# A change to a kernel

A Trainium2 kernel in raw Bass. Each change is traced through the code before it is run; then its result is given, and at the end why.

## The inputs

From the reference program:

~~~python
D_MODEL = 1024
BATCH = 1
SEQ = 256
DEPTH = 1
GRID_W = 64
CTX_LEN = 256
FNET_DIM = 512
FNET_GROUPS = 4
FNET_GROUP_DIM = FNET_DIM // FNET_GROUPS
HG_DIM = 512
HG_HEADS = 4
HG_HEAD_DIM = HG_DIM // HG_HEADS
HG_CHUNK = 16
D_FF = 2816
CONV_K = 3
N_MOD = 6
EPS = 1e-6
OFF_FNET = 0
OFF_Q = OFF_FNET + FNET_DIM
OFF_FF = OFF_Q + HG_DIM
OFF_FB = OFF_FF + HG_DIM
OFF_I = OFF_FB + HG_DIM
OFF_G = OFF_I + HG_DIM
OFF_GA = OFF_G + HG_DIM
OFF_GB = OFF_GA + D_MODEL
IN_DIM = OFF_GB + D_MODEL
N_MEM = 256
MIX_WIDTH = D_MODEL
POOL_WIDTH = MIX_WIDTH // 2
POOL_GROUPS = 4
POOL_GROUP_DIM = POOL_WIDTH // POOL_GROUPS
POOL_WINDOWS = (2, 4, 8, 16)
GLA_VALUE_WIDTH = MIX_WIDTH - POOL_WIDTH
GLA_KEY_WIDTH = GLA_VALUE_WIDTH // 2
GLA_HEADS = 4
GLA_DK = GLA_KEY_WIDTH // GLA_HEADS
GLA_DV = GLA_VALUE_WIDTH // GLA_HEADS
GLA_GATE_RANK = 16
GLA_GATE_NORMALIZER = 16.0
GLA_CHUNK = 64
OFF_Q_2 = POOL_WIDTH
OFF_K = OFF_Q_2 + GLA_KEY_WIDTH
OFF_V = OFF_K + GLA_KEY_WIDTH
def setup_inputs(seed=0):
    out = dict(first_inputs(seed))
    for name, value in second_inputs(seed + 1).items():
        if name != "x":
            out[name + "_2"] = value
    return out
def setup_inputs(seed=0):
    import zlib
    import numpy as np
    out = dict(_drawn_inputs(seed))
    spreads = {}
    factors = {'ctx': 3.802,
     'c_ctx': 3.253,
     'hg_lb': 8.0,
     'hg_onorm_g': 3.762,
     'ffn_conv_b': 7.614,
     'gk_b_2': 3.334,
     'gla_norm_w_2': 2.92,
     'norm_xattn_w_2': 8.0,
     'norm_mem_w_2': 6.968,
     'ffn_conv_b_2': 45.449,
     'norm_ffn_w_2': 8.0}
    for name, (base, spread) in spreads.items():
        noise = np.random.default_rng([zlib.crc32(name.encode()), seed]).standard_normal(out[name].shape)
        drawn = base * np.exp(spread * noise) if base else spread * noise
        out[name] = jnp.asarray(drawn.astype(out[name].dtype))
    for name, factor in factors.items():
        out[name] = (out[name] * factor).astype(out[name].dtype)
    return out
~~~

## The kernel

This version passes the check below. Parts that the changes do not touch are left out, as marked.

~~~python
import itertools
import numpy as np
import concourse.bass as bass
from concourse import mybir
from contextlib import ExitStack
F32 = mybir.dt.float32
F32R = mybir.dt.float32r
U8 = mybir.dt.uint8
ALU = mybir.AluOpType
ACT = mybir.ActivationFunctionType
AX = mybir.AxisListType.X
KT = 8
L = 256
NFF = 22
RAW = 4
HL = 4
MEM0 = 16512
EPS = 1e-6
# ... lines 19 to 25 stand in the diff
    VOFF[_n] = _at
    _at += _w
NVEC = _at
KTILES = {"wk": 8, "wv": 8, "w_in_t": 8, "w_in": 8, "w_a": 4, "w_b": 4, "w_out": 8, "up": 8, "down": 8, "w_in2": 8,
          "w_in2_t": 8, "w_out2": 8, "wq": 8, "wo": 8, "up2": 8, "down2": 8}
IN_Q, IN_FF, IN_G, IN_GA = 4, 8, 20, 24
DLAG = 3
GRING = 4
MEM_ORDER = [3, 4, 5, 6, 7, 0, 1, 2]
# ... lines 35 to 40 left out
for _h in range(1, 4):
    ATT += [("turned", _h - 1), ("scores", _h), ("mix", _h - 1)]
ATT += [("turned", 3), ("mix", 3)]
RESIDUALS = ("w_out", "down", "w_out2", "wo")
# ... lines 45 to 51 stand in the diff
      "g0": (20, 24), "g1": (24, 28), "w_out2": (28, 30), "wo": (30, 32), "y0": (32, 33), "y1": (33, 34)}
def behind(f, i):
# ... lines 54 to 56 left out
def chunk_list():
# ... lines 58 to 60 left out
    def two(name, n):
        one(name, 2 * n)
        one(name, 2 * n + 1)
    def ffn(up, down, beside=()):
# ... lines 65 to 118 left out
def ch(name, n, k0=0):
    return INDEX[name, n, k0]
LAST_IN = ("w_in", IN_GA + 15)
def low_by():
    out = []
    for j, (name, n, _, _) in enumerate(CHUNKS):
        if name == "up" and n in (0, 1, NFF):
            out.append("dve")
        elif (name == "up2" and n in (0, 1, NFF)) or (name, n) == ("down2", NFF - 2):
            out.append("dve")
        elif name in ("up", "down", "up2", "down2") or (name == "wk" and n in (4, 5)) or (name == "wv" and n < 2):
# ... lines 130 to 135 stand in the diff
            out.append("pool" if j % 3 == 0 else "dve")
        elif name in ("w_a", "w_b") or (name == "w_out" and n == 0):
            out.append("pool")
# ... lines 139 to 143 left out
class Signal:
    def __init__(self, sem, events, step=1):
        self.sem, self.order, self.n = sem, list(events), 0
        self.at = {e: step * (i + 1) for i, e in enumerate(self.order)}
    def up(self, event):
        assert self.order[self.n] == event, (event, self.order[self.n])
        self.n += 1
        return self.sem
# ... lines 152 to 154 left out
    def up(self):
        self.n += 1
        return self.sem
# ... lines 158 to 160 left out
    def wait_ge(self, signal, event):
        if signal is None:
            return
        value = event if isinstance(signal, Steps) else signal.at[event]
        if self.passed.get(id(signal), 0) < value:
            self.e.wait_ge(signal.sem, value)
            self.passed[id(signal)] = value
class Ring:
    def __init__(self, n):
        self.until, self.n, self.slot = [(None, None)] * n, 0, {}
    def take(self, key, signal, event):
        assert key not in self.slot, key
        i = self.n % len(self.until)
        self.n += 1
        free, self.until[i] = self.until[i], (signal, event)
        self.slot[key] = i
        return i, free
# ... lines 178 to 180 left out
def program(nc, D):
    with ExitStack() as ctx:
        M = {}
        def put(name, kb, shape, dt=F32):
            M[name] = nc.alloc_sbuf_tensor_at(name, shape, dt, offset=MEM0 + int(kb * 1024))
# ... lines 186 to 189 left out
        put("cst", 5.75, [128, 4])
        put("rc", 5.78125, [128, 48])
# ... lines 192 to 200 stand in the diff
        put("ada_kT", 20, [128, 2, 1024])
        put("cb", 28, [128, 1024])
        put("ada_vM", 32, [128, 1024])
        put("mod", 11.125, [128, 48, 2])
# ... lines 205 to 211 left out
        put("raw", 36, [128, RAW, 1024])
        put("whi", 52, [128, HL, 1024], F32R)
        put("wlo", 68, [128, HL, 1024], F32R)
        put("sq", 84, [128, 2, 512])
# ... lines 216 to 225 stand in the diff
        put("hcl", Z + 16, [128, 8, 512], F32R)
        put("memT", Z + 36, [128, 8, L])
# ... lines 228 to 292 left out
        psum = ctx.enter_context(nc.psum_tensor("bank", [128, 8, 512], F32))
        banks = [psum[:, i, :] for i in range(8)]
        def signal(name, events=(0,), step=1):
            return Signal(ctx.enter_context(nc.semaphore(f"s_{name}")), events, step)
        def landed(name, events=(0,)):
            return signal(f"l_{name}", events, 16)
# ... lines 299 to 316 stand in the diff
            score = signal("score", SCAN)
            heads = signal("heads", [(f, n) for f in range(2) for n in range(2)])
            dft_mm = signal("dft_mm", [("tok", g) for g in range(4)] + [("dim", g) for g in range(4)])
            gate_low = signal("gate_low")
            spread = signal("spread", ("x", "h0", "h1", "w_out", "rsd", "rs1", "g0", "g1", "mem", "w_out2", "wo"))
            pair = signal("pair", PAIRS)
# ... lines 323 to 329 stand in the diff
            by_row = signal("by_row", ("x", "rsd", "w_out2", "wo"))
            scaled_ctx = signal("scaled_ctx", range(KT))
            hch = signal("hch", range(KT))
            sgf = signal("sgf", range(8))
# ... lines 334 to 347 left out
            half = signal("half", [(i, v) for i in range(NFF) for v in range(2)])
# ... lines 349 to 352 left out
            xh = signal("xh", [(name, j) for name in AHEAD for j in range(8)])
# ... lines 354 to 360 left out
            soft = signal("soft", range(4))
            PT = signal("PT", range(4))
# ... lines 363 to 373 stand in the diff
            kc = signal("kc", range(2))
            qx = signal("qx", range(4))
# ... lines 376 to 395 left out
            xl = signal("xl", [(name, j) for name in AHEAD for j in range(8)])
# ... lines 397 to 410 left out
            z2 = signal("z2", range(NFF))
            y = signal("y", range(4))
# ... lines 413 to 420 stand in the diff
            zero = signal("zero", ("ones", 0))
        own_dve = Steps(ctx.enter_context(nc.semaphore("s_own_dve")))
        vec, ident, ones, cst, xT = M["vec"], M["ident"], M["ones"], M["cst"], M["xT"]
        raw, whi, wlo = M["raw"], M["whi"], M["wlo"]
        lin_ring, aux_ring = Ring(4), Ring(4)
        def col(name, i=0, n=1):
            return vec[:, VOFF[name] + i:VOFF[name] + i + n]
        def lin_bank(key):
            return banks[lin_ring.slot[key]]
        def aux_bank(key):
            return banks[4 + aux_ring.slot[key]]
# ... lines 432 to 434 left out
        def lo(j):
            return (S.lo_dve if LOW_BY[j] == "dve" else S.lo_pool), j
# ... lines 437 to 475 left out
        def last_chunk(kind, n):
            if kind == "fnet":
# ... lines 478 to 494 stand in the diff
            ht_free[key] = ht_ring.take(key, signal, event)[1]
        def mem_user(k):
# ... lines 497 to 524 left out
        def pe(e):
            w = Engine(e)
            def weights(c):
                return tuple(x[:, c % HL, :].rearrange("p (k n) -> p k n", k=8) for x in (whi, wlo))
            def lin(name, n, ps, x, free=(None, None), beside=None, late=False):
                c = ch(name, n)
                wh, wl = weights(c)
                xh, xl, high, high_event, low, low_event = x
# ... lines 533 to 549 left out
            def lins(columns, x, lag):
                xh, xl, high, high_event, low, low_event = x
                cs = [ch(name, n) for name, n, _, _ in columns]
                for c, (_, _, _, free) in zip(cs, columns):
                    w.wait_ge(*free)
                    w.wait_ge(S.hi, c)
                for k in range(KT + lag):
                    if k < KT:
                        w.wait_ge(high, high_event(k))
                        for c, (_, _, ps, _) in zip(cs, columns):
                            e.matmul(ps, weights(c)[0][:, k, :], xh(k), start=k == 0, stop=False)
                        w.wait_ge(low, low_event(k))
                        for c, (_, _, ps, _) in zip(cs, columns):
                            e.matmul(ps, weights(c)[0][:, k, :], xl(k), start=False, stop=False)
                    if k >= lag:
                        for c, (_, _, ps, _) in zip(cs, columns):
                            w.wait_ge(*lo(c))
                            t = e.matmul(ps, weights(c)[1][:, k - lag, :], xh(k - lag), start=False,
                                         stop=k - lag == KT - 1)
                            if k - lag == KT - 1:
                                t.then_inc(S.chunk.up(c))
            def lin_parts(columns, x, cut, between=None, one_bank=False):
                xh, xl, high, high_event, low, low_event = x
                for part in (range(cut), range(cut, KT)):
                    for name, n, ps, free in columns:
# ... lines 575 to 578 left out
                        for k in part:
                            first = k == 0 and (n == columns[0][1] or not one_bank)
# ... lines 581 to 591 left out
            def lin_tok(name, n, outs, x, frees):
                xh, xl, high, high_event, low, low_event = x
# ... lines 594 to 615 left out
            def lin_rows(name, chunks, last, outs, x, frees, ready):
                xh, xl, high, high_event, low, low_event = x
                for n in chunks:
# ... lines 619 to 637 left out
                    t.then_inc(S.chunk.up(c))
            def means(key, src, n, signal, event, until, by=0):
                slot, free = aux_ring.take(key, *until)
                w.wait_ge(*free)
                w.wait_ge(S.const, "ones")
                w.wait_ge(signal, event)
                for i in range(n):
                    t = e.matmul(banks[4 + slot][:, i:i + 1], src[:, i * 128:i * 128 + 128], ones[:, by:by + 1],
                                 start=True, stop=True)
                t.then_inc(S.total.up(key))
            def spread(key, bank):
                w.wait_ge(S.inv, key)
                for i in range(rc(key).shape[1]):
                    t = e.transpose(bank[:, i * 128:i * 128 + 128], rc(key)[:, i:i + 1].broadcast_to((128, 128)),
                                    ident[:, :])
                t.then_inc(S.spread.up(key))
            hc_all = (lambda k: M["hch"][:, k, :], lambda k: M["hcl"][:, k, :],
# ... lines 655 to 657 left out
            mn = (lambda k: M["mnh"][:, k, :], lambda k: M["mnl"][:, k, :],
                  S.memx, lambda k: ("hi", k), S.mnl, lambda k: k)
            def of(hi, lo, high, high_event, low, low_event):
                return (lambda k: M[hi][:, k, :], lambda k: M[lo][:, k, :], high, high_event, low, low_event)
# ... lines 662 to 713 stand in the diff
            lin_rows("w_in_t", range(4, 8), 7, [banks[s] for s, _ in slots], hc_all, [f for _, f in slots],
                     [("V", m) for m in range(3)])
            for h in range(4):
                slot, free = lin_ring.take(("q", h), S.qx, h)
# ... lines 718 to 833 left out
            def residual(name, x, turns=0, cut=KT - 1, between=None):
                columns = []
# ... lines 836 to 895 left out
            def slab(f, down, k):
# ... lines 897 to 901 left out
                for j in range(8):
                    if k == 0 and j % 2 == 0:
                        _, free = aux_ring.take(("down", f, j // 2), S.xnew, (down, j + 1))
# ... lines 905 to 972 left out
            for n in (16, 4, 5, 6):
                ring, first = (aux_ring, 4) if n in (16, 4) else (lin_ring, 0)
# ... lines 975 to 1108 left out
        def act(e):
            w = Engine(e)
            at = [0]
            def splits(upto):
                for j in range(at[0], min(upto, NCH)):
                    name, n, k0, k1 = CHUNKS[j]
                    w.wait_ge(S.w[j % RAW], j)
                    if j >= HL:
                        w.wait_ge(S.chunk, j - HL)
                    e.activation(whi[:, j % HL, 0:(k1 - k0) * 128], raw[:, j % RAW, 0:(k1 - k0) * 128],
                                 ACT.Copy).then_inc(S.hi.up(j))
                    at[0] = j + 1
            def root(key, mean, eps=0):
                e.activation(rc(key), mean, ACT.Sqrt, bias=cst[:, eps:eps + 1]).then_inc(S.root.up(key))
            def by_row(key, out, bank):
                w.wait_ge(S.spread, key)
                e.activation(out, bank, ACT.Copy).then_inc(S.by_row.up(key))
            def sqrt_next():
                e.activation(cst[:, 2:3], cst[:, 1:2], ACT.Sqrt)
# ... lines 1128 to 1137 left out
            def mem_step(k):
                memT, first = M["memT"], k == MEM_ORDER[0]
# ... lines 1140 to 1147 left out
                ht = sq_at(("mem", k))[:, 0:L]
                e.activation(ht, memT[:, k, :], ACT.Copy,
                             scale=col("norm_mem_w_2", k)).then_inc(S.memx.up(("scaled", k)))
                w.wait_ge(S.memx, ("scaled", k))
                e.activation(M["mnh"][:, k, :], ht, ACT.Copy).then_inc(S.memx.up(("hi", k)))
            def mem_key(j):
                splits(ch("wk", j) + HL)
                w.wait_ge(S.chunk, ch("wk", j))
                w.wait_ge(S.ada, 47)
                e.activation(M["kT"][:, j, :], lin_bank(("wk", j))[:, 0:L], ACT.Copy).then_inc(S.kT.up(j))
            def mem_value(n):
                splits(ch("wv", 2 * n) + HL)
                splits(ch("wv", 2 * n + 1) + HL)
                w.wait_ge(S.chunk, ch("wv", 2 * n + 1))
                w.wait_ge(S.inv, "mem")
                for m in range(2):
# ... lines 1164 to 1203 stand in the diff
                w.wait_ge(S.chunk, c)
                w.wait_ge(*sq_free["ff", j])
                e.activation(sq_at(("ff", j)), lin_bank(("ff", j))[:, :], ACT.Sigmoid).then_inc(S.sgf.up(j))
            for n in range(4, 8):
                splits(ch("w_in_t", n) + HL)
            for m in range(4):
                w.wait_ge(*((S.tokens, ("V", m)) if m < 3 else (S.chunk, ch("w_in_t", 7))))
                e.activation(M["V"][:, m, :], lin_bank(("V", m))[:, :], ACT.Copy).then_inc(S.V.up(m))
            for h in range(4):
                c = ch("w_in", IN_Q + h)
                splits(c + HL)
                w.wait_ge(S.chunk, c)
                w.wait_ge(*sq_free["q", h])
                e.activation(sq_at(("q", h))[:, 0:L], lin_bank(("q", h))[:, 0:L], ACT.Sigmoid).then_inc(S.sg.up(("q", h)))
            for d in range(2):
                for s in range(2):
                    w.wait_ge(S.keyT, 2 * d + s)
                    e.activation(M["kcT"][:, d, s, :, :], heads_of(aux_bank(("kcT", d, s))[:, :]),
                                 ACT.Copy).then_inc(S.kcT.up(2 * d + s))
            for d in range(2):
                w.wait_ge(S.state, d)
                e.activation(M["S0"][:, d, :, :], heads_of(aux_bank(("S0", d))[:, :]), ACT.Copy).then_inc(S.S0.up(d))
# ... lines 1226 to 1312 left out
            def residual(name):
                if name != "down":
                    splits(ch(name, 0) + HL)
                for j in range(8):
# ... lines 1317 to 1321 left out
                    if name in AHEAD:
# ... lines 1323 to 1326 left out
                        e.activation(M["h2h"][:, j, :], xT[:, j, :], ACT.Copy,
                                     scale=gain_of(name)(j)).then_inc(S.xh.up((name, j)))
# ... lines 1329 to 1420 left out
            for m in range(2):
                w.wait_ge(*((S.chunk, ch("w_in2_t", 3)) if m else (S.tokens, "V2")))
                e.activation(M["V2"][:, m, :], lin_bank(("V2", m))[:, :], ACT.Copy,
                             scale=rc("rsd")[:, m:m + 1]).then_inc(S.V2.up(m))
# ... lines 1425 to 1484 left out
            for b in range(4):
                w.wait_ge(*((S.summed, (1, b)) if b < 3 else (S.chunk, ch("down2", NFF - 1))))
# ... lines 1487 to 1495 left out
        def dve(e):
            w = Engine(e)
            def own():
                return own_dve.up()
            def tt(out, a, b, op):
                return e.tensor_tensor(out, a, b, op)
            def stt(out, a, s, b, o1, o2):
                return e.scalar_tensor_tensor(out=out, in0=a, scalar=s, in1=b, op0=o1, op1=o2)
            at = [0]
            def los(upto):
                for j in range(at[0], min(upto, NCH)):
                    if LOW_BY[j] == "dve":
                        w.wait_ge(S.hi, j)
                        low_half(e, j).then_inc(S.lo_dve.up(j))
                    at[0] = j + 1
# ... lines 1511 to 1527 stand in the diff
                acc = M["ssum"][:, 0, 0:n]
                w.wait_ge(S.sqr, (name, j))
                if j > 1:
                    w.wait_ge(S.sums, (name, j - 1))
                tt(acc, acc, sq_at((name, j))[:, 0:n], ALU.add).then_inc(S.sums.up((name, j)))
            lbs = M["lbs"]
            e.memset(ones[:, 1:2], 1.0 / 128)
            e.memset(ones[:, 0:1], 1.0 / 1024).then_inc(S.const.up("ones"))
            e.memset(cst[:, 0:1], EPS)
            e.memset(cst[:, 3:4], EPS * EPS)
            e.memset(cst[:, 1:2], 1.0).then_inc(S.const.up("cst"))
# ... lines 1539 to 1576 stand in the diff
            e.reciprocal(lbs[:, 0:4], lbs[:, 0:4]).then_inc(own())
            w.wait_ge(own_dve, own_dve.n)
            tt(lbs[:, 12:16], lbs[:, 4:8], lbs[:, 0:4], ALU.mult).then_inc(own())
            w.wait_ge(own_dve, own_dve.n)
            e.tensor_scalar(lbs[:, 16:20], lbs[:, 12:16], -1.0, 1.0, ALU.mult, ALU.add).then_inc(S.lb.up("lb"))
            f, kk, qx, Q2 = M["f"], M["kk"], M["qx"], M["Q2"]
            w.wait_ge(S.hcl, 7)
            for j in range(8):
                d, h = j // 4, j % 4
                w.wait_ge(S.sgf, j)
                w.wait_ge(S.lb, "lb")
                e.tensor_scalar(f[:, :, d, h, :], sq_at(("ff", j)).rearrange("p (w t) -> p w t", w=2),
                                lbs[:, 16 + h:17 + h], lbs[:, 12 + h:13 + h], ALU.mult,
                                ALU.add).then_inc(S.fk.up(("f", j)))
                w.wait_ge(S.fk, ("f", j))
                e.tensor_scalar(kk[:, :, d, h, :], f[:, :, d, h, :], -1.0, 1.0, ALU.mult,
                                ALU.add).then_inc(S.fk.up(("k", j)))
# ... lines 1594 to 1596 left out
            e.memset(suf[:, 1, :, 0:1], 1.0).then_inc(own())
            w.wait_ge(own_dve, own_dve.n)
# ... lines 1599 to 1602 left out
            t.then_inc(own())
            w.wait_ge(own_dve, own_dve.n)
# ... lines 1605 to 1769 left out
            def ffn(f, up):
                others = TAPS1 if f else TAPS2
                for i in range(NFF):
# ... lines 1773 to 1782 left out
                    last = {}
# ... lines 1784 to 1945 left out
            for g in range(4):
                ht = ht_at(("pooled", g))
# ... lines 1948 to 1966 left out
            for h in range(4):
                buf = (zb, az)[h // 2][:, (h % 2) * L:(h % 2) * L + L]
# ... lines 1969 to 2016 left out
            w.wait_ge(S.by_row, "wo")
            ffn(1, "up2")
            for m in range(2):
                part = M["ysum"][:, 2 * m:2 * m + 1]
                w.wait_ge(S.ysq, 2 * m)
                e.tensor_scalar(part, part, 1.0 / 1024, EPS, ALU.mult, ALU.add).then_inc(S.ys.up(m))
# ... lines 2023 to 2029 left out
        def pool(e):
            w = Engine(e)
            at = [0]
            def los(upto):
                for j in range(at[0], min(upto, NCH)):
                    if LOW_BY[j] == "pool":
# ... lines 2036 to 2049 stand in the diff
            w.wait_ge(S.msk, 0)
            e.tensor_copy(M["mask"][:, :], M["maskf"][:, :]).then_inc(S.mask.up(0))
            los(ch(*LAST_IN) + HL + 1)
            def mem_low(k):
                if k != MEM_ORDER[0]:
# ... lines 2055 to 2059 left out
                    e.tensor_tensor(acc, acc, sq_at(("memsq", k))[:, 0:L], ALU.add).then_inc(S.summ.up(k))
                w.wait_ge(S.memx, ("hi", k))
                e.tensor_tensor(M["mnl"][:, k, :], sq_at(("mem", k))[:, 0:L], M["mnh"][:, k, :].bitcast(F32),
                                ALU.subtract).then_inc(S.mnl.up(k))
# ... lines 2064 to 2070 left out
            w.wait_ge(S.xh, ("down", 7))
# ... lines 2072 to 2077 left out
        def sync(e):
            w = Engine(e)
            at = [0]
            def loads(upto):
                for j in range(at[0], min(upto, NCH)):
                    name, n, k0, k1 = CHUNKS[j]
                    if j >= RAW:
                        w.wait_ge(*lo(j - RAW))
                    e.dma_start(raw[:, j % RAW, 0:(k1 - k0) * 128],
                                D[name][n, :, k0 * 128:k1 * 128]).then_inc(S.w[j % RAW].up(j), 16)
                    at[0] = j + 1
# ... lines 2089 to 2096 stand in the diff
                e.dma_start(M["ctxT"][:, s, :], D["ctxT"][:, s, :]).then_inc(S.ctx[i].up(0), 16)
            e.dma_start(vec[:, 0:NVEC1], D["vec"][:, 0:NVEC1]).then_inc(S.vec.up(0), 16)
# ... lines 2099 to 2115 stand in the diff
            steps = iter(range(16, 48))
            def ada_next():
                j = next(steps)
                if j + 3 < 48:
                    w.wait_ge(S.ada, j)
# ... lines 2121 to 2138 left out
            e.dma_start(M["memT"][:, :, :], D["memT"]).then_inc(S.mem.up(0), 16)
# ... lines 2140 to 2143 left out
            w.wait_ge(S.xh, ("down", 7))
# ... lines 2145 to 2158 left out
        def _(e):
            pe(e)
        @block.scalar
        def _(e):
            act(e)
        @block.vector
        def _(e):
            dve(e)
        @block.gpsimd
        def _(e):
            pool(e)
        @block.sync
        def _(e):
            sync(e)
def constants():
# ... lines 2174 to 2178 left out
    scale = 1.0 / np.sqrt(L * 128.0)
# ... lines 2180 to 2192 left out
def kernel(**inputs):
# ... lines 2194 to 2201 left out
    def blocks_t(a):
        nt = a.shape[1] // 256
        return np.ascontiguousarray(
            a.reshape(2, 4, 128, nt, 256).transpose(3, 0, 2, 1, 4).reshape(2 * nt, 128, 1024))
    def blocks_512(a):
        nt = a.shape[1] // 512
# ... lines 2208 to 2213 stand in the diff
        if name == "ffn_conv_w_2":
            return a.reshape(3, 44, 128).transpose(2, 1, 0).reshape(128, 132)
        return a.reshape(n, 128).T
    w2 = x["w_in_2"][0]
    w_in2 = np.concatenate([w2[:, 0:1536], w2[:, 1552:2064], w2[:, 1536:1552],
                            np.zeros((1024, 112), np.float32)], axis=1)
    arrays = {
        "vec": np.ascontiguousarray(np.concatenate([columns(n, w) for n, w in VEC], axis=1)),
        "xT": tokens(x["x"]), "ctxT": tokens(x["ctx"]), "memT": tokens(x["mem_2"]),
# ... lines 2223 to 2230 stand in the diff
        "w_a": blocks(x["w_a"][0]), "w_b": blocks(x["w_b"][0]), "w_out": blocks(x["w_out"][0]),
        "up": blocks(x["ffn_up"][0]), "down": np.ascontiguousarray(x["ffn_down"][0].reshape(NFF, 128, 1024)), "w_in2": blocks(w_in2),
        "w_out2": blocks(x["w_out_2"][0]), "wq": blocks(x["xattn_wq_2"][0]), "wo": blocks(x["xattn_wo_2"][0]),
        "up2": blocks(x["ffn_w_up_2"][0]), "down2": np.ascontiguousarray(x["ffn_w_down_2"][0].reshape(NFF, 128, 1024)),
# ... lines 2235 to 2238 left out
    D = {n: nc.dram_tensor(f"in_{n}", a.shape, mybir.dt.from_np(a.dtype), kind="ExternalInput").ap()
         for n, a in arrays.items()}
    D["out"] = nc.dram_tensor("out_y", (2, 128, 1024), F32, kind="ExternalOutput").ap()
# ... lines 2242 to 2245 left out
~~~

## The check

Each version is built for the chip and then run in the instruction-level simulator with its race detector on. The run must end, and the outputs must be finite and agree with the reference within bounds. A version can fail by a data race, a semaphore race, a deadlock, NaN or inf, wrong values, a read of memory that it has not written, or a refusal by the build. The simulator fills memory that was never written with NaN and refuses most reads of bytes that still belong to an earlier tile.

## Change 1, to the kernel above

~~~diff
--- before.py
+++ after.py
@@ -19,7 +19,7 @@
 VEC = [("c", 8), ("c_ctx", 8), ("ada_b", 48), ("norm1_g", 8), ("norm2_g", 8), ("final_g", 8),
        ("norm_mix_w_2", 8), ("norm_xattn_w_2", 8), ("norm_mem_w_2", 8), ("norm_ffn_w_2", 8),
        ("norm_final_w_2", 8), ("hg_onorm_g", 4), ("gla_norm_w_2", 1), ("hg_lb", 8), ("pool_scale_2", 4),
-       ("gk_b_2", 2), ("ffn_conv_b", 44), ("ffn_conv_b_2", 44), ("ffn_conv_w", 396), ("ffn_conv_w_2", 132)]
+       ("gk_b_2", 2), ("sel", 2), ("ffn_conv_b", 44), ("ffn_conv_b_2", 44), ("ffn_conv_w", 396), ("ffn_conv_w_2", 132)]
 VOFF = {}
 _at = 0
 for _n, _w in VEC:
@@ -45,7 +45,8 @@
 AHEAD = ("down", "w_out2", "wo")
 FTILES = [(f, t) for f in range(2) for t in range(2 * NFF)]
 FPAIRS = [(f, i) for f in range(2) for i in range(NFF)]
-ADA_OF = [[j] + ([j + 6] if j < 2 else []) for j in range(6)] + [list(range(16 + j, 48, 3)) for j in range(3)]
+ADA_OF = [list(range(16 + j, 48, 3)) for j in range(3)]
+TOGETHER = 4
 NVEC1 = VOFF["ffn_conv_b"]
 NORMS = ("x", "h0", "h1", "w_out", "mem", "rsd", "rs1", "g0", "g1", "w_out2", "wo", "y0", "y1")
 RC = {"x": (0, 4), "h0": (4, 8), "h1": (8, 12), "w_out": (12, 14), "mem": (14, 16), "rsd": (16, 18), "rs1": (18, 20),
@@ -130,6 +131,8 @@
             out.append("pool")
         elif (name, n) == ("w_in2", 16):
             out.append("pool")
+        elif j < TOGETHER:
+            out.append("dve")
         elif j <= ch("w_in", IN_Q + 3):
             out.append("pool")
         elif j <= ch(*LAST_IN):
@@ -192,9 +195,9 @@
         put("dft", 6, [128, 1280])
         put("ssum", 6, [128, 2, 512])
         put("fgm", 11.09375, [128, 8])
-        put("cs", 11, [128, 8, 2])
+        put("ab1", 11, [128, 8])
         put("sqs", 94 + 16, [128, 8, 512])
-        put("crow", 94, [1, 2, 1024])
+        put("crow", 94, [1, 1024])
         put("xr", 94, [128, 8, 512])
         put("rsx", 92, [128, 512])
         put("msum", 92, [128, L])
@@ -216,10 +219,9 @@
         put("ht", 88, [128, 2, 512])
         Z = 94
         put("maskf", Z + 100, [128, 1280])
-        put("ada_buf", Z + 48, [128, 6, 1024])
-        put("ada_sc", Z + 76, [128, 8, 1024])
-        put("junk", Z + 32, [128, 1024])
-        put("arow", Z + 108, [2, 1024])
+        put("ada_sc", Z + 44, [128, 8, 8, 256])
+        put("arow", Z + 108, [128, 2, 256])
+        put("cs", Z + 110, [128, 8, 32])
         put("hr", Z + 32, [128, 2, 512])
         put("xg", Z, [128, 8, L])
         put("hch", Z, [128, 8, 512], F32R)
@@ -299,18 +301,20 @@
         class S:
             vec, conv, ident, msk, dft, mem = (landed(n) for n in ("vec", "conv", "ident", "msk", "dft", "mem"))
             poolw, gkw, invc = (landed(n) for n in ("poolw", "gkw", "invc"))
-            crow = landed("crow", ("c", "ctx"))
+            crow = landed("crow")
             sc = [landed(f"sc{k}") for k in range(KT)]
             x = [landed(f"x{i}") for i in range(2)]
             ctx = [landed(f"ctx{i}") for i in range(2)]
-            ada_in = [landed(f"ada{s}", ADA_OF[s]) for s in range(9)]
+            ada_in = [landed(f"ada{s}", ADA_OF[s]) for s in range(3)]
             w = [landed(f"w{s}", range(s, NCH, RAW)) for s in range(RAW)]
             out = landed("out", range(4))
             fw = landed("fw")
             chunk = signal("chunk", range(NCH))
             summed = signal("summed", [(0, j) for j in (1, 3, 5)] + [(1, b) for b in range(3)])
             total = signal("total", ("x", "h0", "h1", "w_out", "mem", "down", "g0", "g1", "w_out2", "wo"))
-            rows = signal("rows", ("cb", "cbx", "rows", "turned"))
+            rows = signal("rows", ("cb",))
+            mod_rows = signal("mod_rows", range(KT))
+            turned = signal("turned", range(KT))
             tokens = signal("tokens", [("V", m) for m in range(3)] + ["fnet", "V2"])
             keyT = signal("keyT", range(4))
             state = signal("state", range(2))
@@ -323,7 +327,8 @@
             mixed = signal("mixed", range(4))
             att = signal("att", ATT)
             hi = signal("hi", range(NCH))
-            rowc = signal("rowc", ("crow", "cs", "cb", "arow0"))
+            rowc = signal("rowc", ("crow", "cs", "cb"))
+            arow = signal("arow", range(KT))
             sqx = signal("sqx", range(8))
             lbe = signal("lbe")
             root = signal("root", NORMS)
@@ -363,11 +368,14 @@
             oh = signal("oh", range(4))
             const = signal("const", ("ones", "cst", "fgm"))
             lb = signal("lb", ("less", "lb"))
-            ada = signal("ada", list(range(8)) + list(range(16, 48)))
+            ada = signal("ada", range(16, 48))
+            modk = signal("modk", range(KT))
+            xr0 = signal("xr0")
+            ab1 = signal("ab1")
+            ssx = signal("ssx", range(1, 8))
             both = signal("both")
             inv = signal("inv", NORMS)
-            mod = signal("mod", ("amul", "amul2"))
-            arow1 = signal("arow1")
+            mod = signal("mod", ("amul2",))
             scaled = signal("scaled", range(KT))
             hcl = signal("hcl", range(KT))
             fk = signal("fk", [(v, j) for j in range(8) for v in ("f", "k")])
@@ -413,8 +421,8 @@
             ys = signal("ys", range(2))
             lo_dve = signal("lo_dve", [j for j in range(NCH) if LOW_BY[j] == "dve"])
             lo_pool = signal("lo_pool", [j for j in range(NCH) if LOW_BY[j] == "pool"])
-            ssx = signal("ssx", range(1, 8))
-            xr = signal("xr", range(KT))
+            xr = signal("xr", range(1, KT))
+            cs0 = signal("cs0")
             mask = signal("mask")
             summ = signal("summ", MEM_ORDER[1:])
             mnl = signal("mnl", MEM_ORDER)
@@ -478,17 +486,16 @@
                 return ch("w_in_t", 2 * n + 1)
             return ch("w_in", (IN_G if kind == "g" else IN_GA) + n)
         def ada_at(j):
-            s = next(s for s in range(9) if j in ADA_OF[s])
-            if s < 6:
-                return s, M["ada_buf"][:, s, :]
-            return s, M["ada_kT"][:, s - 6, :] if s < 8 else M["ada_vM"][:, :]
+            s = (j - 16) % 3
+            return s, M["ada_kT"][:, s, :] if s < 2 else M["ada_vM"][:, :]
         def ht_bank(k):
-            return aux_bank(("ht", k))
-        def row_of(who):
-            first = 4 if who else 2
-            return psum[:, first:first + 2, :].rearrange("p a b -> p (a b)")
+            return M["ht"][:, k % 2, :]
+        def mod_row(k):
+            return banks[5][:, 0:256]
+        def turned_at(k):
+            return banks[6 + k % 2][:, 0:4]
+        c_rows = psum[:, 2:4, :].rearrange("p a b -> p (a b)")
         sq_ring, ht_ring, sq_free, ht_free = Ring(2), Ring(2), {}, {}
-        ht_bank_free = {}
         def sq_user(key, signal, event):
             sq_free[key] = sq_ring.take(key, signal, event)[1]
         def ht_user(key, signal, event):
@@ -662,52 +669,85 @@
             def ahead(name):
                 return of("h2h", "h2l", S.xh, lambda k: (name, k), S.xl, lambda k: (name, k))
             one_row = cst[0:1, 1:2].broadcast_to((1, 128))
-            rows = []
-            for h in range(2):
-                slot, _ = lin_ring.take(("rows", h), *((S.arow1, 0) if h else (S.rowc, "arow0")))
-                rows.append(banks[slot])
-            for who, ring, first in ((0, lin_ring, 0), (1, aux_ring, 4)):
-                w.wait_ge(S.const, "cst")
-                w.wait_ge(S.rowc, "crow")
-                for half in range(2):
-                    slot, _ = ring.take(("row", who, half), S.ada, 7)
-                    t = e.matmul(banks[first + slot], one_row, M["crow"][:, who, half * 512:half * 512 + 512], start=True,
-                                 stop=True)
-                t.then_inc(S.rows.up(("cb", "cbx")[who]))
-            w.wait_ge(S.rowc, "cs")
+            w.wait_ge(S.const, "cst")
+            w.wait_ge(S.rowc, "crow")
+            for half in range(2):
+                t = e.matmul(banks[2 + half], one_row, M["crow"][:, half * 512:half * 512 + 512], start=True, stop=True)
+                lin_ring.until[2 + half] = (S.rowc, "cb")
+            t.then_inc(S.rows.up("cb"))
             def keep_busy(n):
                 for _ in range(n):
-                    e.matmul(banks[3], ident[:, :], M["rsx"][:, :], start=True, stop=True)
-            for k in range(KT):
-                if k == 3:
-                    means("x", M["sqs"][:, 0, :], 4, S.ssx, 7, (S.by_row, "x"))
-                if k == 4:
-                    w.wait_ge(S.ident, 0)
-                    spread("x", aux_bank("x"))
+                    e.matmul(banks[7], ident[:, :], M["sqs"][:, 7, :], start=True, stop=True)
+            def mod_rows(k):
                 w.wait_ge(S.sc[k], 0)
-                for h in range(2):
-                    t = e.matmul(rows[h][0:2, :], M["cs"][:, k, :], M["ada_sc"][:, k, h * 512:h * 512 + 512],
-                                 start=k == 0, stop=k == KT - 1)
-            t.then_inc(S.rows.up("rows"))
-            w.wait_ge(S.by_row, "x")
-            w.wait_ge(S.ada, 7)
+                if k:
+                    w.wait_ge(S.arow, k - 1)
+                for kb in range(KT):
+                    g = 32 * (kb % 4)
+                    t = e.matmul(mod_row(k)[g:g + 32, :], M["cs"][:, kb, :], M["ada_sc"][:, k, kb, :], start=kb < 4,
+                                 stop=kb >= 4, tile_position=(0, g))
+                t.then_inc(S.mod_rows.up(k))
+            def turn_rows(k):
+                w.wait_ge(S.arow, k)
+                if k > 1:
+                    w.wait_ge(S.modk, k - 2)
+                for v in range(2):
+                    t = e.matmul(turned_at(k)[:, 2 * v:2 * v + 2], M["arow"][:, k % 2, v * 128:v * 128 + 128],
+                                 col("sel", 0, 2), start=True, stop=True)
+                t.then_inc(S.turned.up(k))
+            columns = []
+            for j in range(TOGETHER):
+                slot, free = lin_ring.take(("ff", j), S.sgf, j)
+                columns.append((ch("w_in", IN_FF + j), banks[slot][:, :], free))
+            xh, xl, high, high_event, low, low_event = hc_all
+            def step(k, which):
+                first, last = k == 0, k == KT - 1
+                for c, ps, free in (columns[j] for j in which):
+                    if first:
+                        w.wait_ge(*free)
+                        w.wait_ge(S.hi, c)
+                    w.wait_ge(high, high_event(k))
+                    e.matmul(ps, weights(c)[0][:, k, :], xh(k), start=first, stop=False)
+                for c, ps, _ in (columns[j] for j in which):
+                    w.wait_ge(*lo(c))
+                    e.matmul(ps, weights(c)[1][:, k, :], xh(k), start=False, stop=False)
+                for c, ps, _ in (columns[j] for j in which):
+                    w.wait_ge(low, low_event(k))
+                    t = e.matmul(ps, weights(c)[0][:, k, :], xl(k), start=False, stop=last)
+                    if last:
+                        t.then_inc(S.chunk.up(c))
+            w.wait_ge(S.ident, 0)
+            w.wait_ge(S.sqx, 7)
+            means("x", M["sqs"][:, 0, :], 4, S.ssx, 7, (S.by_row, "x"))
             keep_busy(1)
-            slot, _ = aux_ring.take("turned", S.mod, "amul")
-            w.wait_ge(S.rowc, "arow0")
-            w.wait_ge(S.arow1, 0)
-            for j in range(8):
-                t = e.transpose(banks[4 + slot][:, 2 * j:2 * j + 2], M["arow"][:, j * 128:j * 128 + 128],
-                                ident[0:2, 0:2])
-            t.then_inc(S.rows.up("turned"))
-            keep_busy(2)
-            for k in range(KT):
-                ht_bank_free[k] = aux_ring.take(("ht", k), S.hcl, k)[1]
-            columns = []
-            for j in range(2):
-                slot, free = lin_ring.take(("ff", j), S.sgf, j)
-                columns.append(("w_in", IN_FF + j, banks[slot][:, :], free))
-            lins(columns, hc_all, 2)
-            for j in range(2, 8):
+            w.wait_ge(S.rowc, "cs")
+            mod_rows(0)
+            spread("x", aux_bank("x"))
+            turn_rows(0)
+            keep_busy(1)
+            mod_rows(1)
+            step(0, (0, 1))
+            turn_rows(1)
+            step(0, (2,))
+            step(1, (0, 1))
+            mod_rows(2)
+            step(0, (3,))
+            turn_rows(2)
+            step(1, (2, 3))
+            mod_rows(3)
+            for k in range(2, KT - 2):
+                step(k, (0, 1))
+                turn_rows(k + 1)
+                if k + 2 < KT:
+                    mod_rows(k + 2)
+                step(k, (2, 3))
+            turn_rows(KT - 1)
+            for j in range(TOGETHER):
+                for k in (KT - 2, KT - 1):
+                    step(k, (j,))
+            for i in range(4):
+                aux_ring.until[i] = (S.hcl, KT - 1)
+            for j in range(TOGETHER, 8):
                 slot, free = lin_ring.take(("ff", j), S.sgf, j)
                 lin("w_in", IN_FF + j, banks[slot][:, :], hc_all, free)
             slots = [lin_ring.take(("V", m), S.V, m) for m in range(4)]
@@ -1164,40 +1204,55 @@
                     e.activation(M["vM"][:, m, n * 256:n * 256 + 256], lin_bank(("wv", n))[:, m * 256:m * 256 + 256],
                                  ACT.Copy, scale=rc("mem")[:, m:m + 1]).then_inc(S.vM.up((n, m)))
             cs, lbs, crow = M["cs"], M["lbs"], M["crow"]
-            e.dma_start(crow[:, 0, :], D["c_row"]).then_inc(S.crow.up("c"), 16)
-            e.dma_start(crow[:, 1, :], D["cc_row"]).then_inc(S.crow.up("ctx"), 16)
-            w.wait_ge(S.crow, "ctx")
-            e.activation(crow[:, :, :], crow[:, :, :], ACT.Silu).then_inc(S.rowc.up("crow"))
+            e.dma_start(crow[:, :], D["c_row"]).then_inc(S.crow.up(0), 16)
+            w.wait_ge(S.crow, 0)
+            e.activation(crow[:, :], crow[:, :], ACT.Silu).then_inc(S.rowc.up("crow"))
             w.wait_ge(S.vec, 0)
+            w.wait_ge(S.cs0, 0)
             e.activation(cs[:, :, 0], col("c", 0, 8), ACT.Silu)
             e.activation(cs[:, :, 1], col("c_ctx", 0, 8), ACT.Silu).then_inc(S.rowc.up("cs"))
+            w.wait_ge(S.lb, "less")
+            e.activation(lbs[:, 4:12], lbs[:, 4:12], ACT.Exp).then_inc(S.lbe.up(0))
+            w.wait_ge(S.const, "cst")
+            sqrt_next()
             for i in range(8):
                 w.wait_ge(S.x[i // 4], 0)
                 w.wait_ge(S.ctx[i // 4], 0)
                 e.activation(M["sqs"][:, i, :].rearrange("p (v t) -> p v t", v=2), M["xc"][:, :, i, :],
                              ACT.Square).then_inc(S.sqx.up(i))
-                if i == 3:
-                    w.wait_ge(S.rows, "cb")
-                    e.activation(M["cb"][:, :], row_of(0), ACT.Copy).then_inc(S.rowc.up("cb"))
-            w.wait_ge(S.const, "cst")
-            sqrt_next()
+            w.wait_ge(S.rows, "cb")
+            e.activation(M["cb"][:, :], c_rows, ACT.Copy).then_inc(S.rowc.up("cb"))
+            splits(1)
             w.wait_ge(S.total, "x")
             root("x", aux_bank("x")[:, 0:4])
-            by_row("x", M["rsx"][:, :], aux_bank("x"))
-            w.wait_ge(S.lb, "less")
-            e.activation(lbs[:, 4:12], lbs[:, 4:12], ACT.Exp).then_inc(S.lbe.up(0))
-            w.wait_ge(S.rows, "rows")
-            e.activation(M["arow"][:, 0:512], lin_bank(("rows", 0))[0:2, :], ACT.Copy).then_inc(S.rowc.up("arow0"))
-            splits(2)
-            for k in range(KT):
-                w.wait_ge(S.scaled, k)
+            def row(k):
+                w.wait_ge(S.mod_rows, k)
+                if k > 1:
+                    w.wait_ge(S.turned, k - 2)
+                e.activation(M["arow"][:, k % 2, :], mod_row(k), ACT.Copy).then_inc(S.arow.up(k))
+            def operand(k):
+                w.wait_ge(S.modk, k)
+                w.wait_ge(*((S.xr, k) if k else (S.xr0, 0)))
+                if k > 1:
+                    w.wait_ge(S.hcl, k - 2)
                 e.activation(ht_bank(k)[:, L:2 * L], M["xr"][:, k, L:2 * L], ACT.Identity, scale=M["amul"][:, k, 1:2],
                              bias=M["mod"][:, k, 1:2]).then_inc(S.scaled_ctx.up(k))
                 w.wait_ge(S.scaled_ctx, k)
+                w.wait_ge(S.scaled, k)
                 e.activation(M["hch"][:, k, :], ht_bank(k), ACT.Copy).then_inc(S.hch.up(k))
-                if k == 4:
-                    splits(3)
+            row(0)
+            by_row("x", M["rsx"][:, :], aux_bank("x"))
+            splits(2)
+            operand(0)
+            row(1)
+            splits(3)
+            operand(1)
             splits(4)
+            row(2)
+            for k in range(2, KT):
+                operand(k)
+                if k + 1 < KT:
+                    row(k + 1)
             for j in range(8):
                 c = ch("w_in", IN_FF + j)
                 splits(c + HL)
@@ -1511,17 +1566,15 @@
             def inverse(key):
                 w.wait_ge(S.root, key)
                 e.reciprocal(rc(key), rc(key)).then_inc(S.inv.up(key))
-            cb, junk, mod, amul = (M[n] for n in ("cb", "junk", "mod", "amul"))
-            def ada_sum(j, who, out, row):
-                slot, buf = ada_at(j)
-                w.wait_ge(S.ada_in[slot], j)
-                return e.tensor_tensor_reduce(buf if out is None else out, buf, row, 1.0, col("ada_b", j), ALU.mult,
-                                              ALU.add, mod[:, j, who:who + 1])
+            cb, mod, amul = (M[n] for n in ("cb", "mod", "amul"))
             steps = itertools.count(16)
             def ada_step():
                 j = next(steps)
                 w.wait_ge(S.rowc, "cb")
-                ada_sum(j, 0, None, cb[:, :]).then_inc(S.ada.up(j))
+                slot, buf = ada_at(j)
+                w.wait_ge(S.ada_in[slot], j)
+                e.tensor_tensor_reduce(buf, buf, cb[:, :], 1.0, col("ada_b", j), ALU.mult, ALU.add,
+                                       mod[:, j, 0:1]).then_inc(S.ada.up(j))
             def add_squares(name, j, n=L):
                 if j == 0:
                     return
@@ -1539,38 +1592,51 @@
             a0, a1 = col("hg_lb", 0, 4), col("hg_lb", 4, 4)
             w.wait_ge(S.vec, 0)
             tt(lbs[:, 0:4], a0, a1, ALU.max).then_inc(own())
+            e.tensor_scalar(M["ab1"][:, :], col("ada_b", 8, 8), 1.0, None, ALU.add).then_inc(S.ab1.up(0))
             w.wait_ge(own_dve, own_dve.n)
             tt(lbs[:, 4:8], a0, lbs[:, 0:4], ALU.subtract)
             tt(lbs[:, 8:12], a1, lbs[:, 0:4], ALU.subtract).then_inc(S.lb.up("less"))
-            two = (128, 8, 2)
-            for j in range(KT):
-                w.wait_ge(S.rowc, "cb")
-                ada_sum(j, 0, junk[:, :], row_of(0)).then_inc(own())
-                w.wait_ge(S.rows, "cbx")
-                w.wait_ge(own_dve, own_dve.n)
-                ada_sum(j, 1, None, row_of(1)).then_inc(S.ada.up(j))
-                if j == 3:
-                    inverse("x")
-            w.wait_ge(S.rows, "rows")
-            e.tensor_copy(M["arow"][:, 512:1024], lin_bank(("rows", 1))[0:2, :]).then_inc(S.arow1.up(0))
-            w.wait_ge(S.rows, "turned")
-            turned = aux_bank("turned")[:, 0:16].rearrange("p (j w) -> p j w", w=2)
-            tt(turned, turned, col("ada_b", 8, 8).unsqueeze(2).broadcast_to(two), ALU.add).then_inc(own())
-            w.wait_ge(own_dve, own_dve.n)
-            stt(amul[:, :, :], turned, 1.0, col("norm1_g", 0, 8).unsqueeze(2).broadcast_to(two), ALU.add,
-                ALU.mult).then_inc(S.mod.up("amul"))
-            w.wait_ge(S.ada, 7)
-            w.wait_ge(S.mod, "amul")
-            for k in range(KT + 2):
-                if k < KT:
-                    w.wait_ge(*ht_bank_free[k])
-                    w.wait_ge(S.xr, k)
-                    e.tensor_scalar(ht_bank(k)[:, 0:L], M["xr"][:, k, 0:L], amul[:, k, 0:1], mod[:, k, 0:1], ALU.mult,
-                                    ALU.add).then_inc(S.scaled.up(k))
-                if k >= 2:
-                    w.wait_ge(S.hch, k - 2)
-                    tt(M["hcl"][:, k - 2, :], ht_bank(k - 2), M["hch"][:, k - 2, :].bitcast(F32),
-                       ALU.subtract).then_inc(S.hcl.up(k - 2))
+            ssx = M["sqs"][:, 0, :]
+            for i in range(1, 8):
+                w.wait_ge(S.sqx, i)
+                if i > 1:
+                    w.wait_ge(S.ssx, i - 1)
+                tt(ssx, ssx, M["sqs"][:, i, :], ALU.add).then_inc(S.ssx.up(i))
+            inverse("x")
+            def modulation(k):
+                t = turned_at(k)
+                w.wait_ge(S.turned, k)
+                w.wait_ge(S.ab1, 0)
+                e.tensor_scalar(mod[:, k, :], t[:, 0:2], col("ada_b", k), None, ALU.add)
+                e.tensor_scalar(amul[:, k, :], t[:, 2:4], M["ab1"][:, k:k + 1], col("norm1_g", k), ALU.add,
+                                ALU.mult).then_inc(S.modk.up(k))
+            def scaled(k):
+                w.wait_ge(S.modk, k)
+                w.wait_ge(*((S.xr, k) if k else (S.xr0, 0)))
+                if k > 1:
+                    w.wait_ge(S.hcl, k - 2)
+                e.tensor_scalar(ht_bank(k)[:, 0:L], M["xr"][:, k, 0:L], amul[:, k, 0:1], mod[:, k, 0:1], ALU.mult,
+                                ALU.add).then_inc(S.scaled.up(k))
+            def operand_low(k):
+                w.wait_ge(S.hch, k)
+                tt(M["hcl"][:, k, :], ht_bank(k), M["hch"][:, k, :].bitcast(F32), ALU.subtract).then_inc(S.hcl.up(k))
+            los(1)
+            modulation(0)
+            w.wait_ge(S.by_row, "x")
+            tt(M["xr"][:, 0, :].rearrange("p (v t) -> p v t", v=2), M["xc"][:, :, 0, :],
+               M["rsx"][:, :].rearrange("p (v t) -> p v t", v=2), ALU.mult).then_inc(S.xr0.up(0))
+            scaled(0)
+            los(2)
+            operand_low(0)
+            modulation(1)
+            scaled(1)
+            los(3)
+            operand_low(1)
+            los(4)
+            for k in range(2, KT):
+                modulation(k)
+                scaled(k)
+                operand_low(k)
             w.wait_ge(S.lbe, 0)
             tt(lbs[:, 0:4], lbs[:, 4:8], lbs[:, 8:12], ALU.add).then_inc(own())
             w.wait_ge(own_dve, own_dve.n)
@@ -2036,14 +2102,9 @@
                         w.wait_ge(S.hi, j)
                         low_half(e, j).then_inc(S.lo_pool.up(j))
                     at[0] = j + 1
-            ssx = M["sqs"][:, 0, :]
-            for i in range(1, 8):
-                w.wait_ge(S.sqx, i)
-                if i > 1:
-                    w.wait_ge(S.ssx, i - 1)
-                e.tensor_tensor(ssx, ssx, M["sqs"][:, i, :], ALU.add).then_inc(S.ssx.up(i))
+            e.memset(M["cs"][:, :, :], 0.0).then_inc(S.cs0.up(0))
             w.wait_ge(S.by_row, "x")
-            for k in range(KT):
+            for k in range(1, KT):
                 e.tensor_tensor(M["xr"][:, k, :].rearrange("p (v t) -> p v t", v=2), M["xc"][:, :, k, :],
                                 M["rsx"][:, :].rearrange("p (v t) -> p v t", v=2), ALU.mult).then_inc(S.xr.up(k))
             los(ch("w_in", IN_FF + 4) + HL)
@@ -2089,8 +2150,8 @@
             def ada(j):
                 slot, buf = ada_at(j)
                 e.dma_start(buf, D["adaT"][j, :, :]).then_inc(S.ada_in[slot].up(j), 16)
-            def scale(k):
-                e.dma_start(M["ada_sc"][:, k, :], D["ada"][k, :, :]).then_inc(S.sc[k].up(0), 16)
+            def modulation(k):
+                e.dma_start(M["ada_sc"][:, k, :, :], D["ada"][k, :, :, :]).then_inc(S.sc[k].up(0), 16)
             def tokens(i):
                 s = slice(4 * i, 4 * i + 4)
                 e.dma_start(xT[:, s, :], D["xT"][:, s, :]).then_inc(S.x[i].up(0), 16)
@@ -2099,17 +2160,20 @@
             tokens(0)
             tokens(1)
             e.dma_start(ident[:, :], D["ident"]).then_inc(S.ident.up(0), 16)
-            for j in range(8):
-                if j > 5:
-                    w.wait_ge(S.ada, j - 6)
-                ada(j)
-                scale(j)
-            loads(RAW)
+            loads(1)
+            modulation(0)
+            loads(2)
+            modulation(1)
+            loads(4)
+            for k in range(2, KT):
+                modulation(k)
+            loads(RAW + 2)
+            w.wait_ge(S.xr0, 0)
             w.wait_ge(S.xr, KT - 1)
             for j in (16, 17, 18):
                 ada(j)
             loads(HL + RAW)
-            w.wait_ge(S.rows, "rows")
+            w.wait_ge(S.mod_rows, KT - 1)
             e.dma_start(M["maskf"][:, :], D["mask"]).then_inc(S.msk.up(0), 16)
             e.dma_start(M["dft"][:, :], D["dft"]).then_inc(S.dft.up(0), 16)
             e.dma_start(vec[:, NVEC1:NVEC], D["vec"][:, NVEC1:NVEC]).then_inc(S.conv.up(0), 16)
@@ -2208,6 +2272,8 @@
         return np.ascontiguousarray(
             a.reshape(4, 2, 128, nt, 512).transpose(3, 0, 2, 1, 4).reshape(4 * nt, 128, 1024))
     def columns(name, n):
+        if name == "sel":
+            return np.tile(np.eye(32, dtype=np.float32)[:, 0:2], (4, 1))
         a = x[name]
         if name == "ffn_conv_w":
             return a.reshape(9, 44, 128).transpose(2, 1, 0).reshape(128, 396)
@@ -2223,8 +2289,9 @@
         "pool_w": np.ascontiguousarray(x["pool_w_2"][0].transpose(1, 0, 2).reshape(128, 512)),
         "gk_w2": np.ascontiguousarray(x["gk_w2_2"][0]),
         "wk": blocks(x["xattn_wkv_2"][0][:, 0:1024]), "wv": blocks_t(x["xattn_wkv_2"][0][:, 1024:2048]),
-        "ada": np.ascontiguousarray(x["ada_w"][0][:, 1024:2048].reshape(8, 128, 1024)),
-        "c_row": np.ascontiguousarray(x["c"]), "cc_row": np.ascontiguousarray(x["c_ctx"].reshape(1, 1024)),
+        "ada": np.ascontiguousarray(
+            x["ada_w"][0][:, 0:2048].reshape(8, 128, 2, 8, 128).transpose(3, 1, 0, 2, 4).reshape(8, 128, 8, 256)),
+        "c_row": np.ascontiguousarray(x["c"]),
         "adaT": np.ascontiguousarray(x["ada_w"][0].T.reshape(48, 128, 1024)),
         "w_in_t": blocks_512(np.concatenate([x["w_in"][0][:, 0:512], x["w_in"][0][:, 2048:2560]], axis=1)),
         "w_in2_t": blocks_512(w2[:, 1024:1536]), "w_in": blocks(x["w_in"][0]),
~~~

### Trace

1. Hunks in order.
- VEC gains `("sel", 2)` before `ffn_conv_b`, so NVEC1 and NVEC each grow by 2. ADA_OF keeps three slots and `TOGETHER = 4` is new.
- `low_by`: chunks 0..3 go to DVE.
- SBUF: `ab1` at 11, `crow` is one row, `ada_sc` at Z+44 with 64 KB, `arow` at Z+108 with 2 KB, `cs` at Z+110 with 1 KB; `ada_buf` and `junk` are gone.
- Signals: `mod_rows`, `turned`, `arow`, `modk`, `xr0`, `ab1` and `cs0` are new, `ssx` moves from Pool to DVE, and `xr` starts at 1.
- Helpers: `ht_bank` is SBUF `ht`, `mod_row` is bank 5, `turned_at` is banks 6 and 7, `c_rows` is banks 2 and 3.
- The starts of PE, ACT, DVE, Pool and Sync are rewritten. On the host, `sel` and a new `ada` layout are added.

2. Space. Z is 94. `ada_sc` takes 8·8·256·4 = 65536 bytes, so 138..202 KB. `arow` is 202..204 and `cs` 204..205. In bytes: 205·1024 + 16512 = 226432, against 224·1024 = 229376, so 2944 bytes remain. `ab1` is 32 bytes from 11 KB, where `dft` (6 + 5) ends, below `fgm` at 11.09375. `vec` is 149 + 616 = 765 columns, 3060 bytes, up from 3052. Its place is left out.

3. Bytes shared at the start.
- `maskf` (194..199) lies in `ada_sc`; its load follows `w.wait_ge(S.mod_rows, KT - 1)`, after the last read of `ada_sc`.
- `memT` (130..138) ends where `ada_sc` begins.
- `crow` (94..98) lies under `xr[0]` and `xr[1]`. Both writers wait `by_row "x"`, which follows `spread`, and PE ran the `crow` matmuls before that. Matmuls complete in order on PE, so the reads are done.
- `hch[k]` and `xr[k]` share bytes. ACT writes `hch[k]` after `scaled_ctx k` and `scaled k`, the two readers of `xr[k]`.
- `hcl` and `sqs` share 110..126. Does `keep_busy`, reading `sqs[:, 7, :]`, meet `hcl[7]`? Its first read follows `w.wait_ge(S.sqx, 7)`, and its last precedes `turn_rows(1)`. `hcl[7]` needs `modk 7`, hence `turned 7`, hence the earlier PE work.

4. Does the arithmetic of the modulation hold? Host: 2048 columns become (kb, p, v, k, m), transposed to (k, p, kb, v, m), reshaped to (8,128,8,256). `ada_sc[:, k, kb, :]` is thus 128 shift columns, then 128 scale columns. `cs[:, kb, :]` is [128,32]; column 0 is silu(c), column 1 silu(c_ctx), the rest zero. For kb 0..3, g = 0, 32, 64, 96 with start; kb 4..7 add to the same quadrants. The Trainium skill's PSUM page makes the cleared region bank × written quadrants, so kb = 1 starting at g = 32 leaves quadrant 0's bits set and kb = 4 adds. The tile position equals the output's start partition. All 128 rows of `mod_row` are written, so the ACT copy reads nothing unwritten.

5. `turn_rows` computes arow[128,128].T @ sel[128,2]. `sel` is `eye(32)[:, 0:2]` tiled four times, so column w sums rows w, 32+w, 64+w and 96+w: the four partial sums. Columns 0:2 hold shift and 2:4 scale. The second `start=True` in the bank clears only bits, and nothing accumulates later. DVE adds `ada_b` k to the shift, and forms (t + (ada_b[8+k] + 1))·norm1_g for the scale, as before. `ab1` is written after `S.vec` and read after `S.ab1`. Each DVE operation has one PSUM tensor input.

6. Who writes `cs` first? Pool: `e.memset(M["cs"]...)` raises `cs0`. ACT waits for it before both Silu writes, and PE waits `rowc "cs"`. The sequence crow, cs, cb on ACT matches the signal's list.

7. PSUM reuse. The lin ring starts at n = 0 with `until[2]` and `until[3]` set to (rowc, cb). ff0..ff3 take banks 0..3; ff0 and ff1 are free, ff2 and ff3 wait for the `cb` copy. `means` takes aux slot 0, bank 4. Bank 5: `mod_rows(k)` waits `arow k-1`. Banks 6 and 7: `turn_rows(k)` waits `modk k-2`, raised by the second DVE read. `keep_busy` on bank 7 comes before `turn_rows(1)`, on the same engine. Afterwards all aux slots wait `hcl 7`, which implies `modk 7` and `arow 7`.

8. The aux ring formerly took 2 + 1 + 1 + 8 = 12 slots, and now 1. Later aux users therefore shift by one bank. The printed ones use `aux_bank(key)` or the returned slot; the use after `_, free = aux_ring.take(("down", ...))` is left out.

9. Deadlock at the start. ACT: squares, `cb` copy, splits(1), root, row(0), by_row, splits(2), operand(0), row(1). PE: cb, means, mod_rows(0), spread, turn_rows(0), mod_rows(1), step(0,(0,1)).
- Root needs `total x`, which needs `ssx 7`; DVE adds it from the squares. Spread needs DVE's `inverse("x")`.
- `arow 0` comes before by_row, and `turned 0` frees DVE's modulation(0).
- step(0) needs hi 1, lo 1, hch 0 and hcl 0: splits(2), los(2), operand(0) and operand_low(0), none asking for `turned 1`.
- turn_rows(1) needs row(1), whose mod_rows(1) is already issued.
- Next, step(0,(2,)) needs splits(3) and los(3); DVE reaches los(3) after scaled(1), which uses `turned 1` and `xr 1`. step(0,(3,)) needs splits(4), after operand(1), and los(4), after operand_low(1). Both are available.

10. Middle trip, k = 2: step(2,(0,1)) needs hch 2 from modk 2, from turned 2, already issued. turn_rows(3) needs arow 3; ACT does row(3) after operand(2), and mod_rows(3) came earlier. mod_rows(4) waits arow 3. Last trip, k = 5: turn_rows(6), mod_rows(7), step(5,(2,3)). turn_rows(7) needs row(7), after operand(6), which needs turned 6. Then columns 0..3 run k = 6 and 7, raising `chunk` in order. No cycle appears.

11. `ht` slots. ACT and DVE write halves of `ht[:, k%2]` after `hcl k-2`. The other reader, ACT's `hch k-2`, was waited by `operand_low(k-2)`. `operand_low(k)` waits `hch k`, which follows `scaled k`. Each half has one writer. The first later user of `ht_ring` gets no wait from the ring; the printed column work follows `hcl 7` through the chunks.

12. Sync. loads(1), (2), (4) and all eight `sc` loads are issued without waits. loads(6) waits lo 0 and lo 1, both early on DVE. `adaT` 16..18 wait `xr0` and `xr 7`, covering DVE's new read of `xc` as well as Pool's. With `ada` now range(16, 48), ADA_OF puts j = 16, 19, … in slot 0, matching `(j - 16) % 3`. Chunks 0..3 appear in `lo_dve`, since the lists come from LOW_BY, and Pool's `los` skips them.

13. Weighing: no printed line yields a fault. The riskiest new access is the eight column-tiled matmuls into bank 5, closed by distinct quadrants and `w.wait_ge(S.arow, k - 1)`. Remaining doubt lies in the place of `vec`, the shifted aux slots in unseen lines, and the later owners of 138..142, 166..170 and `ht`. The forecast is that the version passes.

Verdict before the run: it passes the check (chance of passing: 82 in 100).

### Result

The version passed the check. It also gave the right result on a Trainium2 chip.

## Why change 1 passed

A near version failed with a data race:

~~~text
PsumBankConflict: PSUM bank conflict (core 0): DVE READ(bank) and the earlier PE WRITE(bank) both use PSUM bank 5, partitions 0-31, and nothing orders them: the earlier instruction is PE instruction #27 and engine DVE is only synchronized with PE instructions through #21.
Prior Instruction I-194 :  PE Matmult out=[dt.float32@bank_set+2560:[[4096, 32], [1, 256]]] in=[dt.float32@ada_sc_80_set+3072:[[16384, 128], [1, 256]], dt.float32@cs_82_set+128:[[256, 128], [1, 32]]] start_tensor_calc=False stop_tensor_calc=True tile_size=(128, 32) tile_position=(0, 0) 
[cut]
~~~

From that version to this one:

~~~diff
--- before.py
+++ after.py
@@ -490,9 +490,9 @@
             return s, M["ada_kT"][:, s, :] if s < 2 else M["ada_vM"][:, :]
         def ht_bank(k):
-            return banks[(6, 7, 4)[k % 3]]
+            return M["ht"][:, k % 2, :]
         def mod_row(k):
             return banks[5][:, 0:256]
         def turned_at(k):
-            return banks[5][:, 256 + 4 * k:260 + 4 * k]
+            return banks[6 + k % 2][:, 0:4]
         c_rows = psum[:, 2:4, :].rearrange("p a b -> p (a b)")
         sq_ring, ht_ring, sq_free, ht_free = Ring(2), Ring(2), {}, {}
@@ -690,4 +690,6 @@
             def turn_rows(k):
                 w.wait_ge(S.arow, k)
+                if k > 1:
+                    w.wait_ge(S.modk, k - 2)
                 for v in range(2):
                     t = e.matmul(turned_at(k)[:, 2 * v:2 * v + 2], M["arow"][:, k % 2, v * 128:v * 128 + 128],
@@ -717,5 +719,5 @@
             w.wait_ge(S.ident, 0)
             w.wait_ge(S.sqx, 7)
-            means("x", M["sqs"][:, 0, :], 4, S.ssx, 7, (S.hcl, KT - 1))
+            means("x", M["sqs"][:, 0, :], 4, S.ssx, 7, (S.by_row, "x"))
             keep_busy(1)
             w.wait_ge(S.rowc, "cs")
@@ -1232,6 +1234,6 @@
                 w.wait_ge(S.modk, k)
                 w.wait_ge(*((S.xr, k) if k else (S.xr0, 0)))
-                if k >= 3:
-                    w.wait_ge(S.hcl, k - 3)
+                if k > 1:
+                    w.wait_ge(S.hcl, k - 2)
                 e.activation(ht_bank(k)[:, L:2 * L], M["xr"][:, k, L:2 * L], ACT.Identity, scale=M["amul"][:, k, 1:2],
                              bias=M["mod"][:, k, 1:2]).then_inc(S.scaled_ctx.up(k))
@@ -1612,6 +1614,6 @@
                 w.wait_ge(S.modk, k)
                 w.wait_ge(*((S.xr, k) if k else (S.xr0, 0)))
-                if k >= 3:
-                    w.wait_ge(S.hcl, k - 3)
+                if k > 1:
+                    w.wait_ge(S.hcl, k - 2)
                 e.tensor_scalar(ht_bank(k)[:, 0:L], M["xr"][:, k, 0:L], amul[:, k, 0:1], mod[:, k, 0:1], ALU.mult,
                                 ALU.add).then_inc(S.scaled.up(k))
~~~

The easiest place to break is PSUM bank 5. PE runs `mod_rows(k + 1)` there while DVE may still be reading the turned rows of k. The wait in `mod_rows`, `w.wait_ge(S.arow, k - 1)`, orders PE behind ACT's copy of the row, not behind DVE's read of the turned rows of k - 1.

What keeps it right is `return banks[6 + k % 2][:, 0:4]`: DVE's turned rows lie outside bank 5. Reuse of banks 6 and 7 is ordered by `w.wait_ge(S.modk, k - 2)`, since `modk` rises on the second DVE read.

The near version had `banks[5][:, 256 + 4 * k:260 + 4 * k]`. The columns were disjoint but the bank was shared. Its message names the PE write by `ada_sc` offset 3072, which is (8 + 4)·256, and `cs` offset 128, which is 4·32: `mod_rows(1)` at kb = 4, the write at tile position (0, 0). DVE had seen PE only through #21. That is likely the end of `turn_rows(0)`, as one `keep_busy` matmul and five of `mod_rows(1)` then reach #27. The DVE read is likely `modulation(0)`; the message does not name its instruction.

The deciding rule stands in the message and in the Trainium skill's PSUM page: two engines may not be in one bank and 32-partition quadrant at once, even at disjoint columns.

The trace in hindsight. Step 7 decided it: it lists the users of banks 5, 6 and 7 with `arow k-1` and `modk k-2`, though it does not say that keeping DVE out of bank 5 is the point. Step 13 ranks the bank 5 matmuls as riskiest but credits quadrants and `arow`; the near version had both and still raced. Recounted: 226432 and 2944 bytes, 765 columns, 12 aux slots before and 1 now. The result settles the open doubts of steps 2, 8 and 13 for this version: the place of `vec`, the shifted aux slots, and later owners of the reused bytes. Those rested on left-out lines, as did step 9's use of chunks 0 to 3 as the `ff` columns.

To carry over. When small PSUM results are placed beside a matmul output that is rewritten each trip, check every reader engine against every PE write by bank and 32-partition quadrant, not by column; a wait on one reader does not by itself order another.
